# A change to a kernel

A Trainium2 kernel in Tile. Each change is traced through the code before it is run; then its result is given, and at the end why.

## The inputs

From the reference program:

~~~python
D_MODEL = 1024
BATCH = 1
SEQ = 512
DEPTH = 2
GRID_W = 64
CTX_LEN = 256
A_WIDTH = 512
B_WIDTH = 512
A_CONV = 3
B_CONV = 31
AB_IN = 3 * A_WIDTH + 2 * B_WIDTH
AB_OUT = A_WIDTH + B_WIDTH
N_HEADS = 16
N_KV_HEADS = 4
HEAD_DIM = 64
Q_GROUP = N_HEADS // N_KV_HEADS
Q_W = N_HEADS * HEAD_DIM
KV_W = N_KV_HEADS * HEAD_DIM
WINDOW = 128
BLOCK = 128
ROPE_THETA = 10000.0
D_FF = 2816
FFN_CONV = 3
EPS = 1e-6
NEG_INF = -1e30
N_EVEN = (DEPTH + 1) // 2
N_ODD = DEPTH // 2
kernel_name = 'hybrid_conv_swa_diffusion_block'
_drawn_inputs = setup_inputs
def setup_inputs(seed: int = 0) -> dict:
    key = jax.random.key(seed)
    ks = jax.random.split(key, 22)
    def nrm(k, shape, s):
        return jax.random.normal(k, shape, jnp.float32) * s
    return {
        'x': nrm(ks[0], (BATCH, SEQ, D_MODEL), 1.0),
        'c': nrm(ks[1], (BATCH, D_MODEL), 1.0),
        'ctx': nrm(ks[2], (BATCH, CTX_LEN, D_MODEL), 1.0),
        'c_ctx': nrm(ks[3], (D_MODEL,), 1.0),
        'w_mod': nrm(ks[4], (DEPTH, D_MODEL, 6 * D_MODEL), 0.5 * D_MODEL ** -0.5),
        'b_mod': nrm(ks[5], (DEPTH, 6 * D_MODEL), 0.02),
        'norm_mix': 1.0 + nrm(ks[6], (DEPTH, D_MODEL), 0.02),
        'norm_ffn': 1.0 + nrm(ks[7], (DEPTH, D_MODEL), 0.02),
        'w_in_ab': nrm(ks[8], (N_EVEN, D_MODEL, AB_IN), D_MODEL ** -0.5),
        'conv_a': nrm(ks[9], (N_EVEN, A_CONV, A_WIDTH), A_CONV ** -0.5),
        'conv_b': nrm(ks[10], (N_EVEN, B_CONV, B_WIDTH), B_CONV ** -0.5),
        'conv_b_bias': nrm(ks[11], (N_EVEN, B_WIDTH), 0.02),
        'ln_b_gain': 1.0 + nrm(ks[12], (N_EVEN, B_WIDTH), 0.02),
        'ln_b_bias': nrm(ks[13], (N_EVEN, B_WIDTH), 0.02),
        'w_out_ab': nrm(ks[14], (N_EVEN, AB_OUT, D_MODEL), AB_OUT ** -0.5),
        'w_qkv': nrm(ks[15], (N_ODD, D_MODEL, Q_W + 2 * KV_W), D_MODEL ** -0.5),
        'w_o': nrm(ks[16], (N_ODD, Q_W, D_MODEL), Q_W ** -0.5),
        'sinks': nrm(ks[17], (N_ODD, N_HEADS), 1.0),
        'w_up': nrm(ks[18], (DEPTH, D_MODEL, 2 * D_FF), D_MODEL ** -0.5),
        'w_conv_ffn': nrm(ks[19], (DEPTH, FFN_CONV, 2 * D_FF), FFN_CONV ** -0.5),
        'w_down': nrm(ks[20], (DEPTH, D_FF, D_MODEL), D_FF ** -0.5),
        'final_norm': 1.0 + nrm(ks[21], (D_MODEL,), 0.02),
    }
def setup_inputs(seed=0):
    import zlib
    import numpy as np
    out = dict(_drawn_inputs(seed))
    spreads = {}
    factors = {'ctx': 23.688,
     'norm_mix': 5.568,
     'norm_ffn': 37.984,
     'conv_b_bias': 64.0,
     'ln_b_gain': 200.0,
     'ln_b_bias': 200.0,
     'sinks': 8.0,
     'final_norm': 20.318,
     'c_ctx': 8.0,
     'w_qkv': 8.0,
     'w_o': 8.0}
    for name, (base, spread) in spreads.items():
        noise = np.random.default_rng([zlib.crc32(name.encode()), seed]).standard_normal(out[name].shape)
        drawn = base * np.exp(spread * noise) if base else spread * noise
        out[name] = __import__('jax').numpy.asarray(drawn.astype(out[name].dtype))
    for name, factor in factors.items():
        out[name] = (out[name] * factor).astype(out[name].dtype)
    return out
~~~

## The kernel

This version passes the check below. Parts that the changes do not touch are left out, as marked.

~~~python
from collections import deque
from contextlib import ExitStack, contextmanager, nullcontext
from functools import partial
import numpy as np
import concourse.bacc as bacc
import concourse.bass as bass
import concourse.tile as tile
from concourse import mybir
from concourse.bass_utils import run_bass_kernel_spmd
F32 = mybir.dt.float32
BF16 = mybir.dt.bfloat16
F32R = mybir.dt.float32r
I32 = mybir.dt.int32
AF = mybir.ActivationFunctionType
ALU = mybir.AluOpType
PSUM = bass.MemoryType.PSUM
P = 128
DM = 1024
KT = DM // P
# ... lines 20 to 27 stand in the diff
NH = 16
NKV = 4
NB = 4
EPS = 1e-6
NEG = -1e30
SCALE = HD ** -0.5
LAT = (0, SEQ)
CTXS = (C0, T)
HALVES = [(0, SEQ // 2), (SEQ // 2, SEQ)]
CB_TAPS = 31
# ... lines 38 to 43 stand in the diff
for _name, _w in (
    ("cc", 16), ("bmod", 96), ("nmix", 16), ("nffn", 16), ("fin", 8), ("conva", 12), ("convb", 124),
    ("convbb", 4), ("lng", 4), ("lnb", 4), ("wcf", 264),
):
    PARAMS[_name] = (_n, _n + _w)
    _n += _w
NPAR = _n
class Kern:
    def __init__(self, tc, a, out):
        self.tc, self.nc, self.a, self.out = tc, tc.nc, a, out
    def run(self):
        with ExitStack() as ctx:
            self.pool = lambda name, bufs=1, **k: ctx.enter_context(self.tc.tile_pool(name=name, bufs=bufs, **k))
# ... lines 57 to 60 left out
            self.turn(self.psum(ps, "psa", {"slot": (4, 1024)})["slot"])
            for s in self.slots:
                self.gap(s)
            with self.phase("start") as ph:
                h, sl = self.start(ph)
            with self.phase("mix") as self.ph:
                self.layer0_output(self.layer0_input(h, sl))
            with self.phase("ffn0") as self.ph:
                self.ffn(0, [LAT, CTXS], 6)
            with self.phase("attn") as self.ph:
# ... lines 71 to 76 left out
                core = ExitStack()
                self.core = core.enter_context(self.phase("core", "right"))
                o = self.attention(*heads)
            wide.close()
            self.turn(self.psum(ps, "psd", {"slot": (4, 512)})["slot"] + self.ps["av"] + self.ps["pt"])
            with self.phase("h1") as self.act:
# ... lines 83 to 89 stand in the diff
    def psum(self, stack, name, tiles):
        pool = stack.enter_context(self.tc.tile_pool(name=name, bufs=1, space=PSUM, reuse_waits="tile"))
        return {t: [pool.tile([P, w], F32, name=f"{t}{i}") for i in range(n)] for t, (n, w) in tiles.items()}
    @contextmanager
    def phase(self, name, side="left"):
        with self.tc.tile_pool(name=name, bufs=1, side=side, reuse_waits="tile") as p:
            yield p
    def setup(self):
        nc, a = self.nc, self.a
# ... lines 99 to 105 stand in the diff
        nc.sync.dma_start(self.par, a["par"])
        self.ident = self.cst.tile([P, P], F32, name="ident")
        nc.sync.dma_start(self.ident, a["ident"])
        self.onesm = self.cst.tile([P, P], F32, name="onesm")
        nc.vector.memset(self.onesm, 1.0)
        self.ones2 = self.cst.tile([P, 2], F32, name="ones2")
        nc.vector.memset(self.ones2, 1.0 / DM)
        self.ones2b = self.cst.tile([P, 2], F32, name="ones2b")
        nc.vector.memset(self.ones2b, 2.0 / DM)
        self.mod = self.cst.tile([P, 2, 48, 2], F32, name="mod")
        self.gain = self.cst.tile([P, 4, KT, 2], F32, name="gain")
        self.csil = self.cst.tile([P, KT, 2], F32, name="csil")
        nc.scalar.activation(self.csil, self.p("cc").rearrange("p (k c) -> p k c", c=2), AF.Silu)
    def p(self, name):
        lo, hi = PARAMS[name]
        return self.par[:, lo:hi]
    def turn(self, slots):
        self.slots, self.slot_i = slots, 0
    def taken(self):
        s = self.slot()
        i = self.slot_i % len(self.slots)
        return s, (self.slots[i:] + self.slots[:i])[:-1]
    def slot(self):
        s = self.slots[self.slot_i % len(self.slots)]
        self.slot_i += 1
        return s
    def split(self, src, hi, lo):
        self.act_mark = self.nc.scalar.copy(hi, src)
        self.mark = self.nc.vector.tensor_tensor(lo, src, hi.bitcast(F32), op=ALU.subtract)
    def weights(self, dram, n=1024, into=None):
        raw = self.wts.tile([P, 1024], F32, name="wraw", tag="wraw", bufs=3)
        self.nc.sync.dma_start(raw[:, :n], dram)
        hi, lo = into or (self.wts.tile([P, 1024], F32R, name=t, tag=t, bufs=3) for t in ("whi", "wlo"))
        self.split(raw[:, :n], hi[:, :n], lo[:, :n])
        return hi, lo
    def spare(self, i, n=1024, tags=("whi", "wlo")):
        return [self.ph.tile([P, n], F32R, name=t, tag=f"{t}{i}") for t in tags]
    def mm3(self, out, w, k, xh, xl, first, last, more=False):
        hi, lo = (t[:, k * P:(k + 1) * P] for t in w)
        mm = partial(self.nc.tensor.matmul, skip_group_check=more)
        mm(out, lo, xh, start=first, stop=False)
        mm(out, hi, xl, start=False, stop=False)
        self.product = mm(out, hi, xh, start=False, stop=last)
    def gemm(self, out, w, rhs, lo, hi, ks=None, ends=None):
        first, last = ends or (0, len(rhs) - 1)
# ... lines 151 to 153 left out
    def wide_gemm(self, slot, w, rhs, segs, ks=None, ends=None):
        for lo, hi in segs:
            self.gemm(slot[:, lo:hi], w, rhs, lo, hi, ks, ends)
# ... lines 157 to 203 left out
            w = pool.tile([P, DM], F32, name="wmod", tag=tag, bufs=1)
# ... lines 205 to 214 left out
        self.todo.extend(partial(row, j) for j in range(j0, j0 + n))
# ... lines 216 to 222 left out
    def new_ss(self):
        self.ss = self.tmp.tile([P, DM], F32, name="ss", tag="ss", bufs=1)
    def square_in(self, k, lo, hi, sq=None):
# ... lines 226 to 229 left out
        if sq is None:
            sq = self.tmp.tile([P, T], F32, name="sq", tag="tA")[:, :hi - lo]
        nc.scalar.activation(sq, self.x[k][:, lo:hi], AF.Square)
        nc.vector.tensor_tensor(self.ss[:, lo:hi], self.ss[:, lo:hi], sq, op=ALU.add)
    def inverse(self, ss, chunks, ones2, comp, eng):
        nc = self.nc
        n = len(chunks)
        for i, c in enumerate(chunks):
            self.stats = nc.tensor.matmul(comp[:, 2 * i:2 * i + 2], ss[:, c:c + P], ones2, start=True, stop=True)
        v, y, t = (self.tmp.tile([P, 6], F32, name=g, tag=g)[:, :n] for g in ("rv", "ry", "rt"))
        means = comp[:, :2 * n].rearrange("p (n c) -> p n c", c=2)[:, :, 0:1].squeeze(2)
        self.means = nc.scalar.activation(v, means, AF.Copy, bias=EPS)
        eng.tensor_scalar(y.bitcast(I32), v.bitcast(I32), -0.5, float(0x5F3759DF), op0=ALU.mult, op1=ALU.add)
        for _ in range(3):
            eng.tensor_tensor(t, y, y, op=ALU.mult)
            eng.tensor_tensor(t, t, v, op=ALU.mult)
            eng.tensor_scalar(t, t, -0.5, 1.5, op0=ALU.mult, op1=ALU.add)
            eng.tensor_tensor(y, t, y, op=ALU.mult)
        return y
    def rstd(self, ss, segs, ones2, slot, eng=None, pool=None, project=None):
# ... lines 250 to 252 left out
        o = slot
        off = segs[0][0] - segs[0][0] % C0
        y = self.inverse(ss, chunks, ones2, o[:, segs[0][0] - off:segs[0][0] - off + 2 * n], eng or nc.gpsimd)
        d = (pool or self.tmp).tile([P, n, P], F32, name="rd", tag="rd", bufs=1)
# ... lines 257 to 259 left out
        if project:
            with self.tc.issue_after(self.stats.ins):
                next(project)
        i = 0
        with self.tc.issue_after(self.product.ins) if project else nullcontext():
            for lo, hi in segs:
                m = (hi - lo) // P
                nc.tensor.matmul(
# ... lines 268 to 274 stand in the diff
        lo, hi = segs[0][0], segs[-1][1]
        xr = self.tmp.tile([P, T], F32, name="xr", tag="tB")
        nc.vector.tensor_tensor(xr[:, lo:hi], self.x[k][:, lo:hi], r, op=ALU.mult)
        t = self.tmp.tile([P, T], F32, name="ht", tag="tC") if raw is None else raw(k, lo)
        for s0, s1 in segs:
            c = 0 if s0 < SEQ else 1
            if s0 == C0 and len(segs) > 1:
                s0 = SEQ
            gain, add = self.gain[:, n, k, c:c + 1], self.mod[:, l, shift * 8 + k, c:c + 1]
            if k < 2:
                nc.scalar.activation(h[k][0][:, s0:s1], xr[:, s0:s1], AF.Identity, scale=gain, bias=add)
                nc.vector.tensor_scalar(t[:, s0:s1], xr[:, s0:s1], gain, add, op0=ALU.mult, op1=ALU.add)
            else:
                nc.scalar.activation(t[:, s0:s1], xr[:, s0:s1], AF.Identity, scale=gain, bias=add)
        if k < 2:
            nc.vector.tensor_tensor(h[k][1][:, lo:hi], t[:, lo:hi], h[k][0][:, lo:hi].bitcast(F32), op=ALU.subtract)
        else:
            self.split(t[:, lo:hi], h[k][0][:, lo:hi], h[k][1][:, lo:hi])
    def modulated(self, h, r, n, l, shift, seg, raw=None):
        for k in range(KT):
            self.mod_in(h, k, r, n, l, shift, [seg], raw)
    def gate_in(self, k, acc, l, chunk, lo, hi):
        c = 0 if lo < SEQ else 1
        self.nc.vector.scalar_tensor_tensor(
            self.x[k][:, lo:hi], acc, self.mod[:, l, chunk * 8 + k, c:c + 1],
            self.x[k][:, lo:hi], op0=ALU.mult, op1=ALU.add,
        )
    def conv3(self, acc, u, w, n):
        nc = self.nc
        nc.scalar.activation(acc[:, :n], u[:, :n], AF.Copy, scale=w[:, 1:2])
        for o, i, j in ((slice(1, n), slice(0, n - 1), 0), (slice(0, n - 1), slice(1, n), 2)):
            nc.vector.scalar_tensor_tensor(acc[:, o], u[:, i], w[:, j:j + 1], acc[:, o], op0=ALU.mult, op1=ALU.add)
    def project(self, w, n, rhs, segs, l, chunk, ms=range(KT), lead=0, late=0, few=(), room={}):
        def close(m, acc, seg):
            self.gate_in(m, acc, l, chunk, *seg)
            self.square_in(m, *seg)
        nl = len(rhs)
        led = [(m, self.weights(w[m], n), self.places(segs)) for m in ms[:lead]]
        for ks in (range(nl - 1), range(nl - 1, nl)):
            for _, ww, accs in led:
                for acc, seg in zip(accs, segs):
                    self.gemm(acc, ww, rhs, *seg, ks)
        for m, _, accs in led:
# ... lines 318 to 320 left out
        for i, m in enumerate(ms[lead:]):
# ... lines 322 to 324 left out
            now = segs
            if m in ms[len(ms) - late:]:
                held.append((m, ww))
                now = segs[:1]
# ... lines 329 to 332 left out
        for i, (m, ww) in enumerate(held):
            if i in few:
                yield
            with self.tc.issue_after(last.ins):
                acc, = self.places(segs[1:])
# ... lines 338 to 340 left out
    def start(self, ph):
        nc, a = self.nc, self.a
        segs = [LAT, CTXS]
# ... lines 344 to 349 left out
        def piece(q):
            room = lambda _: ph.tile([P, 2, 512], F32, name="wmod", tag="wmod", bufs=14)
# ... lines 352 to 358 left out
        room = [[ph.tile([P, DM], F32R, name=t) for t in ("whi0", "wlo0")], None, None]
        first = [self.weights(a["w_in"][m], into=room[m]) for m in range(3)]
# ... lines 361 to 374 left out
        segs = [LAT, CTXS]
        self.cacc, self.taps, self.last, y = [None] * 4, [], None, [None] * 8
        self.glu(0, sl[0], sl[1])
        self.ahead = self.weights(a["w_in"][3])
# ... lines 379 to 388 left out
    def gates(self):
        def room(quarter):
            return self.ph.tile([P, 2, 512], F32, name="wmod", tag=("whi0", "wlo0")[quarter % 2])
        for i in range(6):
            slot = self.slot()
            yield from self.mod_piece(
                0, 16 + 4 * i, 20 + 4 * i, 0, self.a["wm1"][i], slot[:, 0:P], slot[:, 768:768 + P], room)
    def layer0_output(self, y):
        w, segs = self.a["w_out"], [LAT, CTXS]
# ... lines 398 to 400 left out
        first = [self.weights(w[m][:, half], 4 * P) for m in range(3)]
        with self.tc.issue_after(self.tapped.ins):
            first += [self.weights(w[m][:, half], 4 * P, place(m)) for m in range(3, KT)]
        slots = [self.slot() for _ in range(4)]
        self.turn(slots[1:])
        for s, ww in zip(self.slots[:2], first):
            self.wide_gemm(s, ww, y, segs, range(3), (0, 3))
        self.conv_norm(slots[0], y)
        with self.tc.issue_after(self.mean.ins):
            self.wide_gemm(self.slots[2], first[2], y, segs, range(3), (0, 3))
        for m in range(KT):
            with self.tc.issue_after(self.added.ins if m else self.centred.ins):
                s = self.slot()
                self.wide_gemm(s, first[m], y, segs, range(3 if m < 3 else 0, 4), (0, 3))
                for seg in segs:
                    self.gate_in(m, s[:, seg[0]:seg[1]], 0, 2, *seg)
# ... lines 417 to 419 left out
        room = {m: partial(place, m) for m in range(KT)}
        up = self.a["w_up"][0]
        project = self.project([w[m][:, 4 * P:] for m in range(KT)], 4 * P, y[4:], segs, 0, 2, late=KT, few=(2, 5), room=room)
        self.tokens_in_turn(segs, project, (1, 0, 3), [up[0, 0], up[0, 1], up[1, 0]], 3)
# ... lines 424 to 430 stand in the diff
        room = [None] * (len(rest) - len(room)) + list(room)
        self.pre += [self.weights(w, into=i) for w, i in zip(rest, room)]
        self.modulated(self.h, r, *norm, segs[0], raw)
        self.marks = self.mark, self.act_mark
        self.modulated(self.h, self.spread(segs[1]), *norm, segs[1], raw)
    def spread(self, seg, project=None):
        r = self.tmp.tile([P, SEQ], F32, name="r", tag="r", bufs=1)[:, :seg[1] - seg[0]]
# ... lines 438 to 443 left out
    def tap(self, n):
        for _ in range(n):
            left = [j for j, t in enumerate(self.taps) if t]
# ... lines 447 to 450 left out
            self.taps[self.last].popleft()()
    def do(self, n):
        for _ in range(min(n, len(self.todo))):
            self.todo.popleft()()
    def tile_in(self, m, h, segs):
        w = self.ahead
        if m < 19:
            self.ahead = self.weights(self.a["w_in"][m + 1])
        s = self.slot()
        self.wide_gemm(s, w, h, segs)
        self.tap(9)
        return s
    def glu(self, j, v, g):
        nc = self.nc
        sg = self.tmp.tile([P, T], F32, name="sg", tag="tB")
        sigmoid = nc.scalar.activation(sg, g[:, :T], AF.Sigmoid)
# ... lines 467 to 479 stand in the diff
            self.tapped = nc.vector.scalar_tensor_tensor(
# ... lines 481 to 487 stand in the diff
        w = self.p("conva").rearrange("p (j k) -> p j k", k=3)[:, j, :]
        s = []
        for m in range(3):
            s.append(self.tile_in(8 + 3 * j + m, h, segs))
            if m == 0:
                gc = self.tmp.tile([P, T], F32, name="gc", tag="tB")
                nc.scalar.copy(gc, s[0][:, :T])
            next(gates)
        z = self.tmp.tile([P, T], F32, name="z", tag="tA")
        nc.vector.tensor_tensor(z, s[1][:, :T], gc, op=ALU.mult)
        acc = self.tmp.tile([P, T], F32, name="acca", tag="tC")
        self.conv3(acc, z, w, T)
        ya = self.tmp.tile([P, T], F32, name="ya", tag="tB")
# ... lines 501 to 508 stand in the diff
        nc = self.nc
        segs = [LAT, (SEQ + CB_PAD, CB_N)]
        ones = self.ph.tile([P, P], F32, name="ones")
        nc.vector.memset(ones, 2.0 / DM)
        self.new_ss()
        rs = [self.tmp.tile([P, SEQ], F32, name="r", tag="r", bufs=1), self.ph.tile([P, CTX], F32, name="r")]
        for i, (lo, hi) in enumerate(segs):
            n = hi - lo
            at = slot[:, i * SEQ:][:, :n]
            for j, acc in enumerate((self.cs, *self.cacc[2:])):
                mean = nc.tensor.matmul(at, ones, acc[:, lo:hi], start=j == 0, stop=j == 2)
            ss = self.ss[:, lo - lo % SEQ:][:, :n]
            for j, acc in enumerate(self.cacc):
                centred = nc.vector.tensor_tensor(acc[:, lo:hi], acc[:, lo:hi], at, op=ALU.subtract)
                if j == 0:
                    nc.scalar.activation(ss, acc[:, lo:hi], AF.Square)
                else:
                    sq = self.ph.tile([P, SEQ], F32, name="sqb", tag=("whi0", "wlo0")[j % 2])[:, :n]
                    nc.scalar.activation(sq, acc[:, lo:hi], AF.Square)
                    added = nc.vector.tensor_tensor(ss, ss, sq, op=ALU.add)
            if i == 0:
                self.mean, self.centred, self.added = mean, centred, added
            nc.scalar.copy(rs[i], self.rstd(ss, [(0, n)], self.ones2b, at))
        def finish(j, i):
# ... lines 533 to 539 stand in the diff
            sb = self.tmp.tile([P, SEQ], F32, name="sb", tag="tC")[:, :hi - lo]
            nc.scalar.activation(sb, d, AF.Silu, scale=self.p("lng")[:, j:j + 1], bias=self.p("lnb")[:, j:j + 1])
            self.split(sb, *(t[:, d0:d1] for t in out[4 + j]))
# ... lines 543 to 562 stand in the diff
        q = lambda t, i: t[:, 256 * i:256 * i + 256]
        b = {n: [(q(x[0], i), q(x[1], i)) for x in src] for n, src, i in (
            ("11", h[0::2], 0), ("21", h[1::2], 0), ("22", h[1::2], 1),
            *((n, list(zip(self.th, self.tl)), i) for i, n in enumerate(("n1", "t3", "n2", "t4"))))}
        lo, hi = slice(0, 256), slice(256, 512)
# ... lines 568 to 615 stand in the diff
        whole = segs if l == 0 else [LAT]
        wc = self.p("wcf").rearrange("p (l f k) -> p l f k", l=2, k=3)
        h = self.h
        self.todo = deque()
        conds = 2 - l
        self.cb = self.ph.tile([P, conds, DM], F32, name="cb")
        nc.sync.dma_start(self.cb, a["cc_row"][0:conds].partition_broadcast(P))
        def silu():
            with self.tc.issue_after(self.act_mark.ins):
                nc.scalar.activation(self.cb, self.cb, AF.Silu)
        self.todo.append(silu)
        self.mod_rows(l, 40, 4, conds)
        self.mod_rows(l, 44, 4, conds)
        if l == 0:
            self.mod_rows(1, 0, 16, 2)
            self.todo.append(lambda: self.make_gain(2, 1, 1, self.p("nmix")[:, 8:16], 0, 8))
            self.mod_rows(1, 16, 24, 1)
            self.todo.append(lambda: self.make_gain(3, 1, 4, self.p("nffn")[:, 8:16], 0, 8, 1))
        ups = [(f, part) for f in range(NF) for part in range(2)]
        if l:
            self.quarters()
        self.do(11 if l else 3)
        done = [self.slot() for _ in self.pre]
# ... lines 639 to 662 stand in the diff
                    s = done[i]
                elif l:
                    s = u[part]
                else:
                    w = ahead
                    if i + 1 < len(ups):
                        ahead = self.weights(a["w_up"][l, ups[i + 1][0], ups[i + 1][1]])
# ... lines 670 to 675 stand in the diff
            sg = self.tmp.tile([P, T], F32, name="sgf", tag="tC")
# ... lines 677 to 697 stand in the diff
        i = (GROUPS[-1][0] - 1) % ng
        def cb():
# ... lines 700 to 707 stand in the diff
        if l == 0:
            self.tokens_in_turn(segs, project, (2, 1, 0), [a["w_k"][0], a["w_k"][1], a["w_q"][0]])
        else:
            next(project)
            y = self.inverse(self.ss, range(*segs[0], P), self.ones2, self.slot(), nc.vector)
            with self.tc.issue_after(self.stats.ins):
                next(project)
            next(project)
            with self.tc.issue_after(self.product.ins):
                slots = self.turned(segs[0])
            y1 = self.inverse(self.ss, range(*segs[1], P), self.ones2, self.slot(), nc.vector)
# ... lines 719 to 723 left out
    def rope(self, s, tab):
        nc = self.nc
        q, t, y = (self.tmp.tile([P, T], F32, name="rp", tag=g)[:, :SEQ] for g in ("tA", "tB", "tC"))
# ... lines 727 to 732 left out
        nc.vector.tensor_tensor(y, y, t, op=ALU.add)
        return y
    def qkv(self):
        nc, a = self.nc, self.a
        segs = [LAT, CTXS]
# ... lines 738 to 746 stand in the diff
        sl = [self.slot(), self.slot()]
        self.side_by_side(sl, h, segs)
        kk = []
        for i, s in enumerate(sl):
            y = self.rope(s[:, :SEQ], tab)
            for j in range(2):
                hi, lo = (self.ph.tile([P, SEQ + CTX], F32R, name=f"k{c}{2 * i + j}") for c in "hl")
                r = slice(64 * j, 64 * j + 64)
                for d in (j, 1 - j):
                    rd = slice(64 * d, 64 * d + 64)
                    for o, src in ((slice(0, SEQ), y), (slice(SEQ, SEQ + CTX), s[:, C0:T])):
                        nc.scalar.copy(hi[rd, o], src[r])
                        nc.vector.tensor_tensor(lo[rd, o], src[r], hi[r, o].bitcast(F32), op=ALU.subtract)
                kk.append((hi, lo))
        qs = []
        for i in range(KT):
            s = self.slot()
            self.gemm(s[:, :SEQ], wq[i] if i < 2 else self.weights(a["w_q"][i]), h, *LAT)
            pair = self.ph.tile([P, 2, SEQ], F32R, name="qs", tag=f"qs{i}")
            qs += [pair[:, 0, :], pair[:, 1, :]]
            y = self.rope(s[:, :SEQ], tab)
# ... lines 768 to 772 left out
        with self.tc.issue_after(self.copied.ins):
            nc.scalar.activation(self.tmp.tile([P, 1], F32, name="z", tag="z", bufs=4), self.onesm[:, 0:1], AF.Exp)
        vs = []
        wv = [self.weights(a["w_v"][i]) for i in range(2)]
        ps = []
        mask = self.tmp.tile([P, 512], F32, name="mask", tag="rd", bufs=1)
        nc.sync.dma_start(mask, a["mask"][:, P:])
        for b in range(6):
            c = b * P if b < 4 else C0 + (b - 4) * P
            o = self.slot()[:, 0:256]
            for k in range(KT):
# ... lines 784 to 787 left out
                nc.tensor.matmul(o, xh, hi, start=False, stop=k == KT - 1)
            t = self.ph.tile([P, NKV, HD], F32, name=f"v{b}")
# ... lines 790 to 793 left out
    def attention(self, qs, kk, vs, nsink, ps):
# ... lines 795 to 802 left out
        def ahead(n):
# ... lines 804 to 808 left out
        def project(m, ks=range(KT)):
            s = self.ps["av"][1][:, 256 * (m % 2):256 * (m % 2) + 256]
            if ks[0] == 0:
                with self.tc.issue_after(begun[m + 2][0].ins), self.tc.issue_after(begun[m + 2][1].ins):
                    self.wo = self.weights(a["w_o"][m])
            self.gemm(s, self.wo, o, *HALVES[0], ks)
            if ks[-1] == KT - 1:
                self.gate_in(m, s, 1, 2, *HALVES[0])
                self.square_in(m, *HALVES[0], self.tmp.tile([P, 256], F32, name="sq", tag="rd", bufs=1))
        for i, (b, kv) in enumerate(its):
            blocks = self.blocks(b)
            pt = []
            for step in range(len(blocks)):
                ahead(4 * i + 6 + min(step, 3))
                pt.append(self.transposed(step, ps[4 * i:4 * i + 4]))
# ... lines 824 to 829 left out
            begun.append(self.scored)
            av = self.av(i)
            for gg in range(2):
                oh, ol = o[2 * kv + gg]
                self.split(av[:, gg * P:(gg + 1) * P], oh[:, b * P:(b + 1) * P], ol[:, b * P:(b + 1) * P])
# ... lines 835 to 841 left out
    def scores(self, i, b, kv, g, qs, kk, mask, nsink, s):
# ... lines 843 to 847 left out
        mk = mask[:, mask.shape[1] - n:] if b == 0 else mask[:, 0:n]
        q = qs[hd][:, b * P:(b + 1) * P]
        for lo, hi, c0 in ((SEQ - nl, SEQ, kb[0] * P), (SEQ, SEQ + CTX, SEQ)):
            for part in (1, 0):
                nc.tensor.matmul(s[:, lo:hi], q, kk[kv][part][:, c0:c0 + hi - lo], start=part == 1, stop=part == 0)
# ... lines 853 to 860 stand in the diff
        self.scored = scored, nc.scalar.activation(sm[:, :n + 1], sm[:, :n + 1], AF.Exp, scale=-1.0, bias=nm, accum_out=z)
        nc.vector.reciprocal(z, z)
        nc.vector.tensor_scalar(sm[:, :n], sm[:, :n], z, None, op0=ALU.mult)
        return sm
    def transposed(self, i, ps):
# ... lines 866 to 869 left out
        pool, tag = ((self.core, "pt0"), (self.core, "pt1"), (self.tmp, "r"))[i % 3]
        t = pool.tile([P, 512], F32, name="pt", tag=tag, bufs=1)
# ... lines 872 to 879 left out
    def output(self, o):
        a = self.a
        w = a["w_up"][1]
        room = [[self.act.tile([P, DM], F32R, name=f"{t}{i}") for t in ("whi", "wlo")] for i in range(3)]
        self.raw = [self.act.tile([P, 1024], F32, name="raw", tag=f"th{p}") for p in range(KT // 2)]
        def raw(k, lo):
            t = self.raw[k // 2]
            if k % 2 == 0:
                return t[:, 0:512]
            return t[:, 768:1024] if lo == 0 else t[:, 256:768]
# ... lines 890 to 896 stand in the diff
        for p, raw in enumerate(self.raw):
            b = raw.rearrange("p (q n) -> p q n", q=4)
            t, u = (self.tmp.tile([P, T], F32, name="qs", tag=g)[:, :SEQ] for g in ("tA", "tB"))
            nc.vector.tensor_tensor(
                t.rearrange("p (q n) -> p q n", q=2), b[:, 0:3:2, :], b[:, 1:2, :].broadcast_to([P, 2, 256]), op=ALU.subtract)
# ... lines 902 to 904 left out
            for i, src in enumerate((t, u)):
                self.split(src, hi[:, 512 * i:512 * i + 512], lo[:, 512 * i:512 * i + 512])
            self.th.append(hi)
            self.tl.append(lo)
    def turned(self, seg):
        nc = self.nc
        for k in range(KT):
# ... lines 912 to 914 left out
        for half in range(2):
            for c in range(*seg, P):
                slots.append(self.slot())
# ... lines 918 to 920 left out
    def final(self, seg, slots, y, both=True):
        nc = self.nc
        for i, s in enumerate(slots):
            half, c = divmod(i, 2)
            tag, bufs = (("tC", 2), ("tC", 2), ("r", 1), ("rd", 1))[i] if both else (("tA", "tB")[c], 2)
            o = self.tmp.tile([P, 512], F32, name="fo", tag=tag, bufs=bufs)
# ... lines 927 to 932 left out
def _rope_tables():
    rows = SEQ // GRID_W
    row = np.repeat(np.arange(rows), GRID_W).astype(np.float32)
    col = np.tile(np.arange(GRID_W), rows).astype(np.float32)
    nf = HD // 4
    inv = np.float32(10000.0) ** (-np.arange(nf, dtype=np.float32) / np.float32(nf))
# ... lines 939 to 948 left out
def _tiles(w):
    k, m = w.shape
    return np.ascontiguousarray(w.reshape(k // P, P, m // P, P).transpose(2, 1, 0, 3)).reshape(m // P, P, k)
def _cols(v, n):
    v = np.asarray(v)
    return np.moveaxis(v.reshape(*v.shape[:-1], n, P), -1, 0)
def _pack(i):
    d = {}
    x = np.zeros((P, KT, T), np.float32)
    x[:, :, 0:SEQ] = i["x"][0].T.reshape(KT, P, SEQ).transpose(1, 0, 2)
    x[:, :, C0:T] = i["ctx"][0].T.reshape(KT, P, CTX).transpose(1, 0, 2)
# ... lines 960 to 962 left out
    par = {
        "cc": cc.reshape(2, KT, P).transpose(2, 1, 0),
# ... lines 965 to 970 left out
    d["par"] = np.concatenate([np.ascontiguousarray(par[n]).reshape(P, -1) for n in PARAMS], axis=1)
# ... lines 972 to 975 left out
    piece = lambda c: np.ascontiguousarray(wm[0][:, c].reshape(4, 2, P, 512).transpose(0, 2, 1, 3))
# ... lines 977 to 979 left out
    d["wmt"] = np.ascontiguousarray(wm.transpose(0, 2, 1)).reshape(2, 48, P, DM)
# ... lines 981 to 987 left out
    d["w_out"] = _tiles(i["w_out_ab"][0])
    wq, wk, wv = np.split(i["w_qkv"][0], [DM, DM + 256], axis=1)
    d["w_q"], d["w_k"] = _tiles(wq), _tiles(wk)
    d["w_v"] = np.ascontiguousarray(wv.reshape(2, 4, P, 256).transpose(0, 2, 1, 3)).reshape(2, P, 1024)
# ... lines 992 to 999 stand in the diff
def kernel(**inputs):
    arrays = _pack({n: np.asarray(v) for n, v in inputs.items()})
    nc = bacc.Bacc("TRN2", target_bir_lowering=False, num_devices=1, dynamic_dma_scratch_size=1024)
    a = {
        n: nc.dram_tensor(f"in_{n}", v.shape, mybir.dt.from_np(v.dtype), kind="ExternalInput").ap()
        for n, v in arrays.items()
    }
    a["w_down"] = [[a[f"w_down{n}"][l] for n in range(len(GROUPS))] for l in range(2)]
    out = nc.dram_tensor("out_x", (SEQ, DM), F32, kind="ExternalOutput").ap()
# ... lines 1009 to 1012 left out
    return got.reshape(1, SEQ, DM)
~~~

## The check

Each version is built for the chip and then run in the instruction-level simulator with its race detector on. The run must end, and the outputs must be finite and agree with the reference within bounds. A version can fail by a data race, a semaphore race, a deadlock, NaN or inf, wrong values, a read of memory that it has not written, or a refusal by the build. The simulator fills memory that was never written with NaN and refuses most reads of bytes that still belong to an earlier tile. Tile gives a tile its slot at its first write; tiles of one tag take their slots in the order in which the code first writes them, while other ready work may be reordered; a deadlock over slots is found when the kernel is built.

## Change 1, to the kernel above

~~~diff
--- before.py
+++ after.py
@@ -20,8 +20,9 @@
 SEQ = 512
 CTX = 256
 GRID_W = 64
-C0 = SEQ + 2
+C0 = SEQ + 8
 T = C0 + CTX
+TW = 896
 FF = 2816
 NF = FF // P
 HD = 64
@@ -38,6 +39,11 @@
 CB_PAD = 15
 CB_W = CB_PAD + SEQ + CB_PAD + CTX + CB_PAD
 CB_N = SEQ + CB_PAD + CTX
+FEW = 3
+DOWNS = {
+    **{4 * grp + 4 + i: [(grp, 2 * i), (grp, 2 * i + 1)] for grp in range(3) for i in range(4)},
+    17: [(3, 0), (3, 1), (3, 2)], 18: [(3, 3), (3, 4), (3, 5)], 19: [(3, 6), (3, 7)],
+}
 GROUPS = [list(range(i, j)) for i, j in ((0, 4), (4, 8), (8, 12), (12, 17), (17, 22))]
 PARAMS = {}
 _n = 0
@@ -83,7 +89,7 @@
                 self.output(o)
                 core.close()
                 with self.phase("ffn1", "right") as self.ph:
-                    self.ffn(1, HALVES, 6)
+                    self.ffn(1, HALVES, 8)
             ps.close()
     def gap(self, slot):
         self.nc.vector.memset(slot[:, SEQ:C0], 0.0)
@@ -99,7 +105,8 @@
         self.cst = self.pool("cst")
         self.wts = self.pool("wts")
         self.tmp = self.pool("tmp", 2)
-        self.par = self.cst.tile([P, NPAR], F32, name="par")
+        self.dram = self.pool("dram", space=bass.MemoryType.DRAM)
+        self.par = self.cst.tile([P, NPAR + 64], F32, name="par")[:, :NPAR]
         self.x = [self.cst.tile([P, T], F32, name=f"x{k}") for k in range(KT)]
         for k in range(KT):
             nc.sync.dma_start(self.x[k], a["x"][:, k, :])
@@ -268,7 +275,7 @@
                     o[:, lo - off:hi - off], self.onesm, d[:, i:i + m, :].rearrange("p n c -> p (n c)"), start=True, stop=True)
                 i += m
         return o[:, segs[0][0] - off:segs[-1][1] - off]
-    def new_h(self, n=T):
+    def new_h(self, n=TW):
         return [tuple(self.act.tile([P, n], F32R, name="h", tag=f"h{c}{k}") for c in "hl") for k in range(KT)]
     def mod_in(self, h, k, r, n, l, shift, segs, raw=None):
         nc = self.nc
@@ -424,7 +431,7 @@
     def tokens_in_turn(self, segs, project, norm, first, early=1, room=(), raw=None):
         self.pre = [self.weights(w) for w in first[:early]]
         next(project)
-        self.h = self.new_h(segs[-1][1])
+        self.h = self.new_h(-(-segs[-1][1] // P) * P)
         r = self.spread(segs[0], project)
         next(project)
         rest = first[early:]
@@ -467,13 +474,13 @@
         if j == 3:
             with self.tc.issue_after(sigmoid.ins):
                 nc.scalar.activation(self.tmp.tile([P, 1], F32, name="z", tag="z", bufs=4), self.ones2[:, 0:1], AF.Silu)
-        ub = self.ph.tile([P, CB_W], F32, name="ub", tag=f"gh{4 + j}")
+        ub = self.ph.tile([P, TW], F32, name="ub", tag=f"gh{4 + j}")[:, :CB_W]
         for lo, n in ((0, CB_PAD), (CB_PAD + SEQ, CB_PAD), (CB_W - CB_PAD, CB_PAD)):
             nc.gpsimd.memset(ub[:, lo:lo + n], 0.0)
         for dst, (lo, hi) in ((CB_PAD, LAT), (2 * CB_PAD + SEQ, CTXS)):
             nc.vector.tensor_tensor(ub[:, dst:dst + hi - lo], v[:, lo:hi], sg[:, lo:hi], op=ALU.mult)
         w = self.p("convb").rearrange("p (j k) -> p j k", k=CB_TAPS)[:, j, :]
-        acc = self.ph.tile([P, CB_W], F32, name="cacc", tag=f"gl{4 + j}")[:, :CB_N]
+        acc = self.ph.tile([P, TW], F32, name="cacc", tag=f"gl{4 + j}")[:, :CB_N]
         self.cacc[j] = acc
         nc.scalar.activation(acc, ub[:, :CB_N], AF.Identity, scale=w[:, 0:1], bias=self.p("convbb")[:, j:j + 1])
         def tap(t):
@@ -481,7 +488,7 @@
                 acc, ub[:, t:t + CB_N], w[:, t:t + 1], acc, op0=ALU.mult, op1=ALU.add)
         self.taps.append(deque(partial(tap, t) for t in range(1, CB_TAPS)))
         if j == 1:
-            self.cs = self.ph.tile([P, CB_N], F32, name="cs", tag="cs")
+            self.cs = self.ph.tile([P, TW], F32, name="cs", tag="cs")[:, :CB_N]
             self.taps[1].append(lambda: nc.gpsimd.tensor_tensor(self.cs, self.cacc[0], acc, op=ALU.add))
     def conva(self, j, h, segs, gates):
         nc = self.nc
@@ -501,8 +508,12 @@
         nc.vector.tensor_tensor(ya, s[2][:, :T], acc, op=ALU.mult)
         return self.pair(j, ya, T, T)
     def pair(self, j, src, n, width):
-        gh = self.ph.tile([P, width], F32R, name="gh", tag=f"gh{j}")
-        gl = self.ph.tile([P, width], F32R, name="gl", tag=f"gl{j}")
+        if j > 5 and width == SEQ:
+            t = self.ph.tile([P, 2, SEQ], F32R, name="gp", tag=("cb", "wmod")[j - 6])
+            self.split(src[:, :n], t[:, 0, :], t[:, 1, :])
+            return t[:, 0, :], t[:, 1, :]
+        gh = self.ph.tile([P, -(-width // P) * P], F32R, name="gh", tag=f"gh{j}")
+        gl = self.ph.tile([P, -(-width // P) * P], F32R, name="gl", tag=f"gl{j}")
         self.split(src[:, :n], gh[:, :n], gl[:, :n])
         return gh, gl
     def conv_norm(self, slot, out):
@@ -533,7 +544,7 @@
             (lo, hi), (d0, d1) = segs[i], (LAT, CTXS)[i]
             if i == 0:
                 out[4 + j] = tuple(
-                    self.ph.tile([P, T], F32R, name=t, tag=tag)
+                    self.ph.tile([P, TW], F32R, name=t, tag=tag)
                     for t, tag in (("gh", f"gh{4 + j}"), ("gl", ("gl8", "cs", "whi0", "wlo0")[j])))
             d = self.tmp.tile([P, SEQ], F32, name="dn", tag="tB")[:, :hi - lo]
             nc.vector.tensor_tensor(d, self.cacc[j][:, lo:hi], rs[i], op=ALU.mult)
@@ -543,20 +554,66 @@
         for i in range(2):
             for j in range(4):
                 finish(j, i)
+    def weight_sums(self):
+        dma = self.nc.gpsimd.dma_start
+        w = self.a["w_up"][1]
+        add = dict(accum_op=ALU.add)
+        self.sums = {}
+        def batch(f0, f1):
+            n = f1 - f0
+            a11, a21, a12, a22 = (w[f0:f1, i, :, j:j + 512] for i, j in ((0, 0), (0, 512), (1, 0), (1, 512)))
+            s1, s3 = (self.dram.tile([n, P, 512], F32, name=t, tag=f"{t}_{f0}") for t in ("s1", "s3"))
+            s24 = self.dram.tile([n, P, 1024], F32, name="s24", tag=f"s24_{f0}")
+            s2, s4 = s24[:, :, 0:512], s24[:, :, 512:1024]
+            for f in range(f0, f1):
+                self.sums[f] = s1[f - f0], s24[f - f0], s3[f - f0]
+            dma(s1, a21)
+            dma(s3, a11)
+            yield
+            dma(s1, a22, **add)
+            dma(s3, a21, **add)
+            yield
+            dma(s2, s1)
+            yield
+            dma(s2, a11, **add)
+            yield
+            dma(s4, s2)
+            yield
+            dma(s4, a12, **add)
+        under = []
+        todo = deque(range(FEW, NF))
+        while todo or under:
+            if todo:
+                f = todo.popleft()
+                under.append(batch(f, f + 1))
+            under = [b for b in under if next(b, self) is None]
+            yield
     def load_seven(self, f):
-        nc = self.nc
         w = self.a["w_up"][1][f]
-        ra, rb, rc = (self.wts.tile([P, 1024], F32, name="wraw", tag="wraw", bufs=3) for _ in range(3))
-        rd = self.ph.tile([P, 512], F32, name="wrd", tag="wrd")
-        nc.sync.dma_start(ra, w[0])
-        nc.sync.dma_start(rd, w[1][:, 512:])
-        nc.sync.dma_start(rc[:, 512:], w[1][:, :512])
-        nc.vector.tensor_tensor(rc[:, :512], ra[:, :512], ra[:, 512:], op=ALU.add)
-        nc.vector.tensor_tensor(ra[:, 512:], ra[:, 512:], rd, op=ALU.add)
-        nc.vector.tensor_tensor(rb[:, :512], ra[:, 512:], ra[:, :512], op=ALU.add)
-        nc.vector.tensor_tensor(rb[:, 512:], rb[:, :512], rc[:, 512:], op=ALU.add)
-        return ra, rb, rc, rd
-    def seven(self, f, parts, h, then):
+        s1, s24, s3 = self.sums[f]
+        for parts in ((w[0][:, :512], s1), (s24,), (s3, w[1][:, :512]), (w[1][:, 512:],)):
+            raw, n = self.wts.tile([P, 1024], F32, name="wraw", tag="wraw", bufs=3), 0
+            for p in parts:
+                self.nc.sync.dma_start(raw[:, n:n + p.shape[1]], p)
+                n += p.shape[1]
+            yield raw[:, :n]
+    def next_seven(self, raws, out, first=False):
+        for i, raw in enumerate(raws):
+            if i == 0 and first:
+                for j in range(2):
+                    hi, lo = (self.ph.tile([P, SEQ], F32R, name=t, tag=f"{t}{4 + j}") for t in ("gh", "gl"))
+                    self.split(raw[:, 512 * j:512 * j + 512], hi, lo)
+                    out.append((hi, lo))
+            else:
+                if i == 3:
+                    hi, lo = (self.act.tile([P, DM], F32R, name=f"{t}2") for t in ("whi", "wlo"))
+                else:
+                    hi, lo = (self.wts.tile([P, 1024], F32R, name=t, tag=t, bufs=3) for t in ("whi", "wlo"))
+                n = raw.shape[1]
+                self.split(raw, hi[:, :n], lo[:, :n])
+                out.extend((hi[:, j:j + 512], lo[:, j:j + 512]) for j in range(0, n, 512))
+            yield
+    def seven(self, f, parts, h, then, early, late):
         nc = self.nc
         xa, va, ya = (self.slot()[:, :256] for _ in range(3))
         ua, ug = (self.ph.tile([P, SEQ], F32, name=n, tag=f"{n}{f % 2}") for n in ("ua", "ug"))
@@ -568,48 +625,32 @@
         def product(acc, w, n, start=False):
             for k in range(4):
                 self.mm3(acc, w, k, *b[n][k], start and k == 0, k == 3, not start)
-        (a11, s1), (s2, s4), (s3, a12), (a22,) = parts
+        a11, s1, s2, s4, s3, a12, a22 = parts
         product(xa, a11, "11", True)
         nc.scalar.copy(ua[:, lo], xa)
         product(va, s1, "n1", True)
         nc.scalar.activation(ug[:, hi], va, AF.Copy, scale=-1.0)
-        then(0)
+        then()
+        early()
         product(xa, s2, "n2")
         nc.scalar.copy(ua[:, hi], xa)
         product(va, s4, "22")
-        then(1)
+        nc.vector.tensor_tensor(ua[:, hi], ua[:, hi], va, op=ALU.add)
+        then()
+        product(ya, a12, "21", True)
+        nc.vector.tensor_tensor(ua[:, lo], ua[:, lo], ya, op=ALU.add)
         product(xa, s3, "t3")
         nc.vector.tensor_tensor(ug[:, hi], ug[:, hi], xa, op=ALU.subtract)
-        product(ya, a12, "21", True)
-        then(2)
+        then()
+        late()
         product(xa, a22, "t4")
-        then(3)
-        nc.vector.tensor_tensor(ua[:, hi], ua[:, hi], va, op=ALU.add)
-        nc.vector.tensor_tensor(ua[:, lo], ua[:, lo], ya, op=ALU.add)
         nc.scalar.activation(ug[:, lo], xa, AF.Copy, scale=-1.0)
+        then()
         return ua, ug
-    def late(self, i):
+    def late_room(self, i):
         return [self.act.tile([P, DM], F32R, name=f"{t}{i}") for t in ("whi", "wlo")]
     def quarter_room(self, p):
         return [pool.tile([P, 1024], F32R, name=t, tag=f"{t}{p}") for t, pool in (("th", self.act), ("tl", self.ph))]
-    def halves(self, hi, lo):
-        return (hi[:, :512], lo[:, :512]), (hi[:, 512:], lo[:, 512:])
-    def split_seven(self, raws, i, first=False):
-        raw = raws[i]
-        if first:
-            out = []
-            for j in range(2):
-                hi, lo = (self.ph.tile([P, SEQ], F32R, name=t, tag=f"{t}{4 + j}") for t in ("gh", "gl"))
-                self.split(raw[:, 512 * j:512 * j + 512], hi, lo)
-                out.append((hi, lo))
-            return out
-        if i == 3:
-            hi, lo = (self.act.tile([P, DM], F32R, name=f"{t}2")[:, :512] for t in ("whi", "wlo"))
-            self.split(raw, hi, lo)
-            return [(hi, lo)]
-        hi, lo = (self.wts.tile([P, 1024], F32R, name=t, tag=t, bufs=3) for t in ("whi", "wlo"))
-        self.split(raw, hi, lo)
-        return self.halves(hi, lo)
     def ffn(self, l, segs, ng):
         nc, a = self.nc, self.a
         n = segs[-1][1]
@@ -639,24 +680,27 @@
         self.side_by_side(done, h, segs)
         nf = len(done)
         if l == 0:
+            sums = self.weight_sums()
             with self.tc.issue_after(self.marks[0].ins), self.tc.issue_after(self.marks[1].ins):
                 ahead = self.weights(a["w_up"][l, ups[nf][0], ups[nf][1]], into=self.spare(0))
         else:
-            raws = self.load_seven(nf // 2)
-            self.parts = [self.split_seven(raws, i, i == 0) for i in range(4)]
+            ahead = []
+            for _ in self.next_seven(self.load_seven(FEW), ahead, True):
+                pass
         g = []
         def up(f):
-            nonlocal ahead, raws
+            nonlocal ahead
             acc = []
-            if l and 2 * f >= nf:
-                now = self.parts
-                if f + 1 < NF:
-                    raws = self.load_seven(f + 1)
-                    self.parts = []
-                def then(i):
-                    if f + 1 < NF:
-                        self.parts.append(self.split_seven(raws, i))
-                u = self.seven(f, now, h, then)
+            if l and f >= FEW:
+                now, ahead = ahead, []
+                then = self.next_seven(self.load_seven(f + 1), ahead) if f + 1 < NF else iter(())
+                head = deque(partial(down, *t) for t in DOWNS.get(f, ()))
+                fresh = any(f == grp[0] for grp in GROUPS)
+                early = lambda: [head.popleft()() for _ in range(0 if fresh else len(head) // 2)]
+                late = lambda: head and head.popleft()()
+                u = self.seven(f, now, h, lambda: next(then, None), early, late)
+                for t in head:
+                    t()
             for part in range(2):
                 i = 2 * f + part
                 if i < nf:
@@ -670,6 +714,8 @@
                     s = self.slot()
                     self.wide_gemm(s, w, h, whole)
                     self.do(1)
+                    if part:
+                        next(sums, None)
                 t = self.tmp.tile([P, T], F32, name="cf", tag=("tA", "tB")[part])
                 self.conv3(t, s, wc[:, l, 22 * part + f, :], n)
                 acc.append(t)
@@ -677,21 +723,21 @@
             nc.scalar.activation(sg[:, :n], acc[1][:, :n], AF.Silu)
             nc.vector.tensor_tensor(sg[:, :n], sg[:, :n], acc[0][:, :n], op=ALU.mult)
             g.append(self.pair(f % ng, sg, n, n))
-        def down(grp):
-            for m in range(KT):
-                room = (self.spare(m % 3) if m % 3 < 2 else None) if l == 0 else self.late(m % 2)
-                w = self.weights(a["w_down"][l][grp][m], len(GROUPS[grp]) * P, room)
-                s = self.slot()
-                self.wide_gemm(s, w, g[GROUPS[grp][0]:GROUPS[grp][-1] + 1], whole)
-                for lo, hi in whole:
-                    self.gate_in(m, s[:, lo:hi], l, 5, lo, hi)
-                if grp < 2:
-                    self.do(1)
+        def down(grp, m):
+            room = (self.spare(m % 3) if m % 3 < 2 else None) if l == 0 else self.late_room(m % 2)
+            w = self.weights(a["w_down"][l][grp][m], len(GROUPS[grp]) * P, room)
+            s = self.slot()
+            self.wide_gemm(s, w, [g[f] for f in GROUPS[grp]], whole)
+            for lo, hi in whole:
+                self.gate_in(m, s[:, lo:hi], l, 5, lo, hi)
+            if grp < 2:
+                self.do(1)
         for grp, fs in enumerate(GROUPS):
             for f in fs:
                 up(f)
-                if grp and f == fs[0]:
-                    down(grp - 1)
+                if l == 0 and grp and f == fs[0]:
+                    for m in range(KT):
+                        down(grp - 1, m)
         self.do(len(self.todo))
         self.new_ss()
         wd, last = a["w_down"][l][-1], g[GROUPS[-1][0]:]
@@ -700,8 +746,7 @@
             t = self.ph.tile([P, 2, DM], F32R, name="wcb", tag="cb")
             return t[:, 0, :], t[:, 1, :]
         if l == 0:
-            room = {4: partial(self.spare, 0), 5: partial(self.spare, 1), 7: cb}
-            room[6] = partial(self.spare, i, n, ("gh", "gl"))
+            room = {4: partial(self.spare, 0), 5: partial(self.spare, 1), 7: cb, 6: partial(self.spare, i, TW, ("gh", "gl"))}
         else:
             room = {4 + p: partial(self.quarter_room, p) for p in range(4)}
         project = self.project(wd, len(last) * P, last, segs, l, 5, lead=2, late=6, few=(2, 4), room=room)
@@ -738,9 +783,9 @@
         h = self.h
         tab = self.ph.tile([P, 2, SEQ], F32, name="tab")
         nc.sync.dma_start(tab, a["rope"])
-        sink = self.ph.tile([P, NH], F32, name="sink")
+        sink = self.ph.tile([P, P], F32, name="sink")[:, :NH]
         nc.sync.dma_start(sink, a["sinks"].partition_broadcast(P))
-        nsink = self.ph.tile([P, NH], F32, name="nsink")
+        nsink = self.ph.tile([P, P], F32, name="nsink")[:, :NH]
         nc.vector.tensor_scalar(nsink, sink, -1.0, None, op0=ALU.mult)
         wq = [self.pre[2], self.weights(a["w_q"][1], into=[
             self.ph.tile([P, DM], F32R, name="wq", tag=f"qs{i}") for i in (KT - 2, KT - 1)])]
@@ -853,8 +898,8 @@
         if i % 10 < 6:
             sm = self.tmp.tile([P, T], F32, name="sm", tag=("tA", "tB", "tC")[i % 10 % 3])
         else:
-            sm = self.core.tile([P, 642], F32, name="sm", tag=f"sm{i % 10}")
-        nm, z = (self.tmp.tile([P, 1], F32, name=t, tag=t, bufs=4) for t in ("nm", "z"))
+            sm = self.core.tile([P, 768], F32, name="sm", tag=f"sm{i % 10}")
+        nm, z = (self.tmp.tile([P, w], F32, name=t, tag=t, bufs=4)[:, :1] for t, w in (("nm", 32), ("z", 1)))
         scored = nc.vector.tensor_tensor_reduce(
             sm[:, :n], s[:, SEQ - nl:SEQ + CTX], mk, -SCALE, nsink[:, hd:hd + 1], ALU.add, ALU.min, nm)
         nc.gpsimd.tensor_copy(sm[:, n:n + 1], nsink[:, hd:hd + 1])
@@ -890,7 +935,6 @@
         half = self.project(a["w_o"], DM, o, HALVES[1:], 1, 2, few=(1, 3))
         self.tokens_in_turn(
             HALVES, half, (3, 1, 3), [w[f, part] for f in range(3) for part in range(2)], 0, room, raw)
-        self.room = room
     def quarters(self):
         nc = self.nc
         self.th, self.tl = [], []
@@ -992,8 +1036,8 @@
     wo = i["w_o"][0].reshape(4, 2, 2, HD, DM).transpose(0, 2, 1, 3, 4).reshape(DM, DM)
     d["w_o"] = _tiles(wo)
     d["w_up"] = np.stack([_tiles(i["w_up"][l]).reshape(2, NF, P, DM).transpose(1, 0, 2, 3) for l in range(2)])
-    even_odd = d["w_up"][1, 3:].reshape(NF - 3, 2, P, KT // 2, 2, P).transpose(0, 4, 2, 1, 3, 5)
-    d["w_up"][1, 3:] = even_odd.reshape(NF - 3, 2, P, DM)
+    even_odd = d["w_up"][1, FEW:].reshape(NF - FEW, 2, P, KT // 2, 2, P).transpose(0, 4, 2, 1, 3, 5)
+    d["w_up"][1, FEW:] = even_odd.reshape(NF - FEW, 2, P, DM)
     for n, fs in enumerate(GROUPS):
         d[f"w_down{n}"] = np.stack([_tiles(i["w_down"][l][fs[0] * P:(fs[-1] + 1) * P]) for l in range(2)])
     return {n: np.ascontiguousarray(v) for n, v in d.items()}
~~~

### Trace

1. Hunks in order.
- `C0` 514 to 520, `T` 770 to 776, new `TW = 896`: all `[P, T]` tiles, PSUM slot columns, `gap`.
- `FEW`: the first f that goes through `seven`; `DOWNS`: schedule of layer-1 `down` calls.
- `ffn(1, HALVES, 8)`: `ng` 6 to 8, tags of `g`.
- DRAM pool `dram`; `par` padded by 64 columns.
- `new_h`, `tokens_in_turn`, `ub`, `cacc`, `cs`, `pair`, `conv_norm`: widths padded to 896 or a multiple of 128; `pair` puts j = 6, 7 in tags `cb`, `wmod`.
- `weight_sums`: GpSimd DMAs with `accum_op` into DRAM tiles `s1_f`, `s3_f`, `s24_f`.
- `load_seven`, `next_seven`: generators; tags `wraw`, `whi`, `wlo`, `gh4/5`, `gl4/5`, `whi2`, `wlo2`.
- `seven`: products reordered, `early`/`late` hooks take PSUM slots.
- `ffn`: `sums` advanced in layer 0; `down(grp, m)`; `room[6]` width.
- `sink`, `nsink`, `sm`, `nm` padded; `self.room` removed; `FEW` in `_pack`.

2. Do the sums exist in time? `next(sums, None)` runs once per f with part 1 in the last branch. Layer 0 has `early=3`, so `nf = 3`; i = 2f+1 ≥ 3 gives f = 1..21, 21 calls. Each of the calls 1..19 starts one batch, and every call advances all batches under way. A batch has five yields, and its sixth `next` issues `dma(s4, a12, **add)` and ends it. Batch 3 starts at call 1 and ends at call 6. Batch f starts at call f−2 and ends at call f+3. Call 21 is the last, so f = 18 is the last complete batch. Batch 19 gets calls 17..21, five advances: `dma(s4, s2)` is issued, the add of `a12` is not. Batch 20 gets four advances: `s2` complete, `s4` never written. Batch 21 gets three: `s2 = s1` only, no `a11`, no `s4`.

3. Is the generator drained elsewhere? `sums` is local to `ffn`. The lines after the group loop are `self.do(len(self.todo))`, `self.new_ss()`, `wd, last = ...`, `i = ...`, `cb`, `room`, `project`, then `tokens_in_turn`; all stand printed and none calls `next(sums`. The condition needs checking again: the diff puts `if part: next(sums, None)` after `self.do(1)` in the `else` branch, which `i < nf` and `elif l` skip. `NF = 2816 // 128 = 22`. Is `nf` 3? `tokens_in_turn(segs, project, (1, 0, 3), [up[0,0], up[0,1], up[1,0]], 3)` fills `self.pre` with three, `rest` is empty, `done` has three. For f = 1, part 1 has i = 3, not below 3, so it counts. The 21 calls stand; 19 batches need 19 + 5 = 24. A smaller `nf` would give at most 22 calls, still short.

4. Who reads those bytes? In layer 1, `load_seven(f + 1)` runs for f+1 = 4..21 and `load_seven(FEW)` first. Its second group is `(s24,)`, loaded whole: `dma_start(raw[:, 0:1024], s24)`. For f = 19 all 1024 columns are written, but `s4` lacks `a12`: finite and wrong. For f = 20, columns 512..1023 of `s24_20` were written by no instruction. That load is traced in `seven(19)` at the second `then()`. The same holds for `s24_21`. The `split` of this raw gives `s4` hi and lo, which `product(va, s4, "22")` uses, then `ua[:, hi] += va`, so the content reaches `g[20]`, the last `w_down` group and the output. Unwritten memory holds NaN in the simulator. `dma(s2, s1)` wrote the first half, and tag `s24_20` has no earlier tile, so the refusal for bytes of an earlier tile does not obviously apply. The read is still one of memory never written.

5. Is the build refused before that? The Trainium skill, "DMA: Bandwidth & Descriptors", ties accumulate to the GpSimd queue; `dma = self.nc.gpsimd.dma_start` meets it. Both sides are float32, so no cast. Each transfer is `[1, 128, 512]` with 2 KiB runs, about 128 descriptor pairs over 16 engines. `dynamic_dma_scratch_size=1024` is small beside the 16 KiB carveout; whether eight descriptors per engine plus completion fit, the Trainium skill does not say. The SBUF total cannot be formed: pools are partly left out. Growth in layer 0: 16 `h` tiles and about 13 `gh`/`gl` tags by roughly 500 bytes each, near 15 KiB, which makes a refusal for space possible. Operand alignment at `C0 = 520` is a whole float32 element.

6. Order among the sum DMAs. The same page says an accumulating DMA must wait on the earlier one's semaphore, and one queue does not order them. The destinations are pool tiles, whose reads and writes Tile tracks: `dma(s1, a22, **add)` follows `dma(s1, a21)` on tile `s1`, `dma(s2, s1)` reads it afterwards. `dma(s4, s2)` reads and writes disjoint halves of one row. No race follows from the printed lines.

7. The algebra for complete batches. Old: `rc[:, :512] = a11 + a21` (s3), `ra[:, 512:] = a21 + a22` (s1), `rb[:, :512] = s1 + a11` (s2), `rb[:, 512:] = s2 + a12` (s4). The new batch forms the same four with `a11 = w[f,0,:512]`, `a21 = w[f,0,512:]`, `a12 = w[f,1,:512]`, `a22 = w[f,1,512:]`. `ahead` fills as a11, s1, s2, s4, s3, a12, a22, matching the unpacking. The reordered adds to `ua[:, hi]` and `ua[:, lo]` still follow their copies.

8. Life of the `g` tags with `ng = 8`. Group 0 (f 0..3) goes down in f = 4..7, all inside or just after `seven`, before `pair`; g[8] reuses `gh0` after that. Group 1 (4..7) goes down in 8..11, reuse starts at f = 12. Group 2 (8..11) in 12..15, reuse at 16. Group 3 (12..16) in 17..19; g[20] reuses tag 4 of g[12] after f = 19. With `fresh` at f = 4, 8, 12, 17 nothing runs early, and g[16] exists from `up(16)`. The first `gh4/5` weights are read in `seven(3)`, before g[4]. Tag `cb`: g[6] overwrites the conditioning rows. `self.do(11)` clears silu plus 8 rows, so `cb` has no later reader if `mod_rows` queues one entry a row; the body is left out. Sizes: `[P, 2, 512]` is 4 KiB, equal to `cb` with `conds = 1`.

9. Slots of `whi`/`wlo`, three each. Per f three allocations (i = 0, 1, 2). The new a11/s1 takes the slot of the current a11/s1 after both products; new s2/s4 after the second pair; new s3/a12 after `product(xa, s3)`; `whi2` after `product(xa, a22)`. Each `then()` follows the last reader in code, so no cycle arises. `down` uses `late_room` and one `wraw`, split at once. PSUM: `down` calls `self.slot()` while `xa`, `va`, `ya` are live. `psd` turns 4 slots plus `av` and `pt`; one or two extra slots per `seven` stay clear of the three live ones if the ring has five or more; the counts are left out.

10. `T = 776` against `gates`, which uses `slot[:, 768:768 + P]` of its own slot, is unchanged in kind; `gap` now zeroes 8 columns and `_pack` zeroes `x` there. `sm` needs n+1 ≤ 641 columns and has 768. Whether `self.room` has a reader lies in omitted lines; `late_room` replaces its visible role.

11. Weighing. The short drive of `sums` is certain on every schedule. A space refusal is only possible. At run time the load of `s24_20` is the first detectable event; the wrong `s4` of f = 19 shows only at the end. The check may report it as an unwritten read or as NaN met by the load, split or matmul. Since the tile is partly written and fresh memory is filled with NaN, the forecast is failure with NaN, with an unwritten-read report the close alternative.

Verdict before the run: it produces NaN or inf (chance of passing: 3 in 100).

### Result

The version produced NaN or inf.

~~~text
NonfiniteError: s24_6707 has 65536 nan elements, 50%
~~~

## Trying a fix

Step 2 found this fault: 21 advances where 24 are needed. A tile `s24` has 128 × 1024 elements, and 65536 is the 128 × 512 half `s4`, unwritten in batches 20 and 21. Draining `sums` before layer 0 ends supplies the missing steps, also batch 19's add.

~~~diff
--- before.py
+++ after.py
@@ -740,4 +740,7 @@
                         down(grp - 1, m)
         self.do(len(self.todo))
+        if l == 0:
+            for _ in sums:
+                pass
         self.new_ss()
         wd, last = a["w_down"][l][-1], g[GROUPS[-1][0]:]
~~~

The drain issues the last 3 + 2 + 1 = 6 DMAs, so all 19 batches are complete in program order before layer 1 loads them, and Tile orders the loads after them. No tile is added beyond those already made. The six come in one run on the GpSimd queue, ahead of `inverse`, but one steady call already issues eight. A wrong value hidden behind the NaN remains the main risk. Chance of passing: 87 in 100.

The patched version passed the check.

The run confirms that the drained program passes the check; it was not run on a chip. The patch cures the fault: all 19 batches now finish. The patch gives up the spreading of the last six sum DMAs, which now follow the last layer-0 `up`. Advancing `sums` in layer 0's `down` as well is another place to mend, untested.

## Why change 1 failed

The deciding rule comes from the code: a Python generator left unfinished issues none of its remaining instructions, and Tile can order only what was issued. Before the change, `load_seven` loaded the weights and formed every sum with `nc.vector.tensor_tensor` in the same call, so no count of calls in layer 0 could leave one out.

A chip would be harmed too: the missing DMAs are absent from the program, so for f = 20 and 21 `product(va, s4, "22")` would use stale DRAM bytes.

The trace in hindsight. Steps 2, 3 and 4 decided it, and the deciding points in them hold: the short drive, the missing drain and the load of the unwritten half. One clause of step 10 does not: `late_room` is `late` renamed and does not replace `self.room`, which has no printed reader. This has no bearing on the fault.

The runs settle two doubts. The build accepted the SBUF growth and the GpSimd DMAs under `dynamic_dma_scratch_size=1024` (step 5). The half-written DRAM tile was reported as NaN, not as an unwritten read (steps 4 and 11).

Step 5 rested on an estimate of space. Step 8 called the body of `mod_rows` left out, but the line `self.todo.extend(partial(row, j) for j in range(j0, j0 + n))` is printed and queues one entry a row; most of the rest is left out. Step 8 (the rest of `mod_rows`), step 9 (PSUM ring size) and step 10 (readers of `self.room`) rested on left-out lines; the patched version leaves all of these as they were and passed. The missing `a12` at f = 19, named in step 4, has the same cause and is gone in the patched version.

To carry over. When a change spreads instruction emission over a generator that another loop advances, count the `next` calls that the loop's branches really make against the starts plus the steps that follow a batch's first (here 19 + 5), and look for a final drain that would make up a shortfall. Then check that every column a later load reads was written by an emitted instruction.
